# A change to a kernel

A Trainium2 kernel in Tile. Each change is traced through the code before it is run; then its result is given, and at the end why.

## The inputs

From the reference program:

~~~python
D_MODEL = 2048
BATCH = 1
SEQ = 512
DEPTH = 1
CHUNK = 64
PLE_DIM = 256
EPS = 1e-6
A_HEADS = 8
A_HEAD_DIM = 128
A_WIDTH = A_HEADS * A_HEAD_DIM
IDX_HEADS = 16
IDX_DIM = 64
TOPK_MAX = 256
R_HEADS = 8
R_KEY_DIM = 128
R_VAL_DIM = 128
R_WIDTH = R_HEADS * R_VAL_DIM
ROPE_BASE = 10000.0
N_BUCKETS = 32
MAX_DISTANCE = 128
SPLITS = (A_WIDTH, A_WIDTH, A_WIDTH, A_WIDTH,
          IDX_HEADS * IDX_DIM, IDX_DIM, IDX_HEADS,
          R_HEADS * R_KEY_DIM, R_HEADS * R_KEY_DIM,
          R_WIDTH, R_WIDTH,
          D_MODEL, D_MODEL)
IN_WIDTH = int(sum(SPLITS))
SPLIT_POINTS = tuple(int(s) for s in np.cumsum(SPLITS)[:-1])
kernel_name = 'hybrid_dsa_retention_gated_block'
_drawn_inputs = setup_inputs
def setup_inputs(seed: int = 0) -> dict:
    key = jax.random.key(seed)
    ks = jax.random.split(key, 14)
    f32 = jnp.float32
    x = jax.random.normal(ks[0], (BATCH, SEQ, D_MODEL), f32)
    p = jax.random.normal(ks[1], (DEPTH, BATCH, SEQ, PLE_DIM), f32)
    offsets = jax.random.randint(ks[2], (BATCH, 1), 0, 64) * CHUNK
    positions = (offsets + jnp.arange(SEQ)[None, :]).astype(jnp.int32)
    w_in = jax.random.normal(ks[3], (DEPTH, D_MODEL, IN_WIDTH), f32) * D_MODEL ** -0.5
    norm_gain = 1.0 + 0.02 * jax.random.normal(ks[4], (DEPTH, D_MODEL), f32)
    w_a_out = jax.random.normal(ks[5], (DEPTH, A_WIDTH, D_MODEL), f32) * A_WIDTH ** -0.5
    w_b_out = jax.random.normal(ks[6], (DEPTH, R_WIDTH, D_MODEL), f32) * R_WIDTH ** -0.5
    w_o = jax.random.normal(ks[7], (DEPTH, D_MODEL, D_MODEL), f32) * D_MODEL ** -0.5
    ret_gn_gain = 1.0 + 0.02 * jax.random.normal(ks[8], (DEPTH, R_WIDTH), f32)
    w_ple = jax.random.normal(ks[9], (DEPTH, PLE_DIM, D_MODEL), f32) * PLE_DIM ** -0.5
    w_ple_gate = jax.random.normal(ks[10], (DEPTH, D_MODEL, D_MODEL), f32) * D_MODEL ** -0.5
    rel_bias = 0.5 * jax.random.normal(ks[11], (N_BUCKETS, A_HEADS), f32)
    final_gain = 1.0 + 0.02 * jax.random.normal(ks[12], (D_MODEL,), f32)
    return {'x': x, 'p': p, 'positions': positions, 'w_in': w_in, 'norm_gain': norm_gain,
            'w_a_out': w_a_out, 'w_b_out': w_b_out, 'w_o': w_o, 'ret_gn_gain': ret_gn_gain,
            'w_ple': w_ple, 'w_ple_gate': w_ple_gate, 'rel_bias': rel_bias,
            'final_gain': final_gain}
def setup_inputs(seed=0):
    import zlib
    import numpy as np
    out = dict(_drawn_inputs(seed))
    spreads = {}
    factors = {'norm_gain': 4.383, 'ret_gn_gain': 8.0, 'rel_bias': 3.247, 'final_gain': 2.908}
    for name, (base, spread) in spreads.items():
        noise = np.random.default_rng([zlib.crc32(name.encode()), seed]).standard_normal(out[name].shape)
        drawn = base * np.exp(spread * noise) if base else spread * noise
        out[name] = __import__('jax').numpy.asarray(drawn.astype(out[name].dtype))
    for name, factor in factors.items():
        out[name] = (out[name] * factor).astype(out[name].dtype)
    return out
~~~

## The kernel

This version passes the check below. Parts that the changes do not touch are left out, as marked.

~~~python
import collections
import contextlib
import heapq
import math
import concourse.bass as bass
import concourse.tile as tile
from concourse import mybir
F32 = mybir.dt.float32
F32R = mybir.dt.float32r
BF = mybir.dt.bfloat16
F16 = mybir.dt.float16
I32 = mybir.dt.int32
AF = mybir.ActivationFunctionType
OP = mybir.AluOpType
L = 512
D = 2048
KT = D // 128
NH = 8
NT = L // 128
EPS = 1e-6
NEG = -1e30
TOFF = [0, 128, 384, 768]
JOFF = [0, 512, 1024]
IOFF = [0, 0, 256, 640]
TWO_PI_INV = 1.0 / (2.0 * math.pi)
ROUND = 12582912.0
PI_A, PI_B = 6.25, 0.03125
# ... lines 28 to 34 stand in the diff
    with contextlib.ExitStack() as ctx:
        cp = ctx.enter_context(tc.tile_pool(name="consts", bufs=1))
        up = ctx.enter_context(tc.tile_pool(name="slots", bufs=U_BUFS))
        bp = ctx.enter_context(tc.tile_pool(name="big", bufs=BIG_BUFS))
        wp = ctx.enter_context(tc.tile_pool(name="weights", bufs=W_BUFS))
        sm = ctx.enter_context(tc.tile_pool(name="small", bufs=8))
        pp = ctx.enter_context(tc.tile_pool(name="psum", bufs=8, space=bass.MemoryType.PSUM))
        dp = ctx.enter_context(tc.tile_pool(name="dram", bufs=1, space=bass.MemoryType.DRAM))
        if MANUAL:
            ctx.enter_context(tc.manual_schedule())
        def U(name, dt=F32):
            return up.tile([128, L], dt, name=name, tag="u")
        def B(name, dt=F32):
            return bp.tile([128, 1280], dt, name=name, tag="b")
        def P(name):
            return pp.tile([128, L], F32, name=name, tag="p")
        def S(name, n):
            return sm.tile([128, n], F32, name=name, tag=f"s{n}")
        def tok(t):
            return slice(128 * t, 128 * t + 128)
        raws = []
        units = []
        loaded = {}
        raw_tiles = {}
        unfinished = {}
        state = {"raw": 0, "split": 0, "rate": BG_RATE, "hold": False, "owed": False}
        in_raws, in_big, added = set(), set(), set()
        def raw(src, k0, nk, cols, plus=None):
            raws.append((src, k0, nk, cols, plus))
            return len(raws) - 1
        def block(src, chunks, cols=128):
            ids, k0 = [], 0
            for nk in chunks:
                ids.append(len(units))
                units.append((raw(src, k0, nk, cols), None, nk, cols))
                k0 += nk
            return ids
        def block_pair(s1, s2):
            b11, b12, b21, b22 = (s1, 0), (s2, 0), (s1, 8), (s2, 8)
            first = len(units)
# ... lines 75 to 78 left out
            return list(range(first, first + 7))
        def block_wide_pair(s1, s2):
            ks = range(0, 8, 2)
            t = [raw(s2, k, 2, 512, (s2, k + 8)) for k in ks]
            w11, w21, w22 = ([raw(s, k + o, 2, 512) for k in ks] for s, o in ((s1, 0), (s1, 8), (s2, 8)))
            s = [raw(s1, k, 2, 512, (s2, k)) for k in ks]
            in_big.update(t)
            first = len(units)
            for r, plus in ((t, (s1, 0)), (w11, None), (w21, None), (w22, None), (t, (s1, 8)), (t, None), (s, None)):
                units.extend((r[n], plus and (plus[0], plus[1] + k), 2, 512) for n, k in enumerate(ks))
            return [list(range(i, i + 4)) for i in range(first, first + 28, 4)]
        def view(t, nk, cols):
            return t.rearrange("p a c -> p (a c)")[:, 0:nk * cols].rearrange("p (a c) -> p a c", c=cols)
        def add_block(r, b):
            src, k0 = b
            _, _, nk, cols, _ = raws[r]
            pool.dma_start(out=view(raw_tiles[r], nk, cols), in_=src[:, k0:k0 + nk, :], accum_op=OP.add)
        def load_to(n):
            need = max((u[0] for u in units[:n]), default=-1) + 1
            while state["raw"] < need:
                i = state["raw"]
                src, k0, nk, cols, plus = raws[i]
                if nk * cols <= L and i < 4:
                    t = U("wraw4").rearrange("p (a c) -> p a c", c=128)
                elif i in in_big:
                    t = B("wt").rearrange("p (a c) -> p a c", c=128)
                else:
                    t = wp.tile([128, 8, 128], F32, name="wraw", tag="wraw", bufs=RAW_BUFS)
                sp.dma_start(view(t, nk, cols), src[:, k0:k0 + nk, :])
                raw_tiles[i] = t
                if plus is not None:
                    later(12 if i in in_big else 0, lambda i=i, plus=plus: add_block(i, plus))
                state["raw"] += 1
        def split_to(n, lag=1):
            while state["split"] < min(n, len(units)):
                i = state["split"]
                load_to(i + 1)
                r, plus, nk, cols = units[i]
                if r in unfinished:
                    unfinished[r]()
                raw = view(raw_tiles[r], nk, cols)
                if i in in_raws:
                    t = wp.tile([128, 2, 512], F32R, name="whl", tag="wraw", bufs=RAW_BUFS)
                    h, l = t[:, 0:1], t[:, 1:2]
                elif nk * cols == L:
                    h, l = (U(n, F32R).rearrange("p (a c) -> p a c", c=cols) for n in ("wh4", "wl4"))
                else:
                    h, l = (view(wp.tile([128, 8, 128], F32R, name=n, tag=n), nk, cols) for n in ("wh", "wl"))
                act.activation(h, raw, AF.Copy)
                def rest(r=r, plus=plus, l=l, raw=raw, h=h):
                    if unfinished.pop(r, None) is None:
                        return
                    dve.tensor_sub(l, raw, h.bitcast(F32))
                    if isinstance(plus, int):
                        dve.tensor_add(raw, raw, view(raw_tiles[plus], nk, cols))
                    elif plus is not None:
                        later(ADD_LAG if r in in_big and r not in added else 0, lambda: add_block(r, plus))
                        added.add(r)
                unfinished[r] = rest
                later(lag, rest)
                loaded[i] = (h, l)
                state["split"] += 1
        todo = collections.deque()
        bg = collections.deque()
        soon = []
        tick = [0, 0]
        def later(n, f):
            if n <= 0:
                return f()
            tick[1] += 1
            heapq.heappush(soon, (tick[0] + n, tick[1], f))
        def step():
            tick[0] += 1
            while soon and soon[0][0] <= tick[0]:
                heapq.heappop(soon)[2]()
# ... lines 154 to 160 stand in the diff
        def drain():
            while todo or soon:
                step()
        def ksteps(ids):
            return [(i, k) for i in ids for k in range(units[i][2])]
        def gemms(jobs, ahead=None, order=None, each=None):
            pss = [P(j[4]) for j in jobs]
            seqs = [ksteps(j[0]) for j in jobs]
            late = order is not None
            order = order or range(len(seqs[0]))
            for s in order:
                for ps, seq, (_, w, parts, c, _) in zip(pss, seqs, jobs):
                    i, k = seq[s]
                    if k == 0:
                        split_to(i + (ahead or AHEAD) - (late and s > 0))
                        load_to(i + AHEAD + LOADS)
                    h, l = loaded[i]
                    a, b = parts[s][0][:, c], parts[s][1][:, c]
                    o = ps[:w.stop - w.start, c]
                    pe.matmul(o, h[:, k, w], a, start=(s == order[0]), stop=False)
                    pe.matmul(o, h[:, k, w], b, start=False, stop=False)
                    pe.matmul(o, l[:, k, w], a, start=False, stop=(s == order[-1]))
                    step()
                if each is not None:
                    each(s)
            return pss
        ALL = slice(0, L)
        def gemm(ids, parts, name, c=ALL, order=None):
            return gemms([(ids, slice(0, 128), parts, c, name)], order=order)[0]
        LO, HI = slice(0, 256), slice(256, 512)
        PRODUCTS = ("s3", "a11", "a12", "s4", "s2", "a22", "s1")
        RUNS = [(n, part) for part, ns in enumerate(((0, 1), (0, 1), (2, 3), (2, 3, 4), (4, 5), (5, 6), (6,)))
# ... lines 193 to 196 left out
        def gemm_pair(ids, X, done, late=False):
            p, v, q, r = (P("ps_" + n) for n in ("p", "v", "q", "r"))
            E = {}
            def copy(n, src):
                E[n] = U(n)
                act.activation(E[n], src, AF.Copy)
# ... lines 203 to 206 left out
            def last():
# ... lines 208 to 224 left out
            for at, (n, part, ks) in enumerate(runs):
                at = max(at - 4, 0) if late else at
                i, o = ids[n], banks[n]
                if at in SPLIT_AT and not (late and at == 2):
                    split_to(ids[0] + SPLIT_AT[at], 5 if at == 2 else 1)
                if at in LOAD_AT:
                    load_to(ids[LOAD_AT.index(at)] + AHEAD + LOADS)
                w, c = loaded[i][part], (ALL, LO)[part]
                first = ended[n] == 0
                for k in ks:
                    ended[n] += 1
                    pe.matmul(o[:, c], w[:, k], X[PRODUCTS[n]][k][:, c], start=(n < 4 and first and k == 0),
                              stop=(ended[n] == 16), skip_group_check=True)
                    count += 1
                    if count % 2 == 0:
                        step()
                if ended[n] == 16 and n in after:
                    after[n]()
        def combos(lo, hi, name, keep=None):
            X = {n: [None] * 8 for n in PRODUCTS}
            T = {}
            def parts(n, k, src, sign=1.0):
                t = U(name + n, F32R)
                act.activation(t[:, LO], src, AF.Copy, scale=sign)
                if sign > 0:
                    dve.tensor_sub(t[:, HI], src, t[:, LO].bitcast(F32))
                else:
                    dve.scalar_tensor_tensor(t[:, HI], src, sign, t[:, LO].bitcast(F32), op0=OP.mult, op1=OP.subtract)
# ... lines 253 to 255 left out
                else:
                    later(6, lambda: sp.dma_start(dst, t.bitcast(F32)))
# ... lines 258 to 264 left out
            def one(k, i):
# ... lines 266 to 268 left out
                elif i == 1:
                    sums(k)
                    parts("s3", k, T[k][1][:, LO])
                elif i == 2:
                    parts("s1", k, T[k][0][:, LO])
                    parts("s2", k, T[k][0][:, HI])
                else:
                    parts("s4", k, T.pop(k)[1][:, HI])
                    parts("a22", k, hi(k)[:, HI])
            return X, one
        X_STEPS = 4
# ... lines 280 to 289 stand in the diff
            for n in (2 * h, 2 * h + 1):
                g, m = ((GB, 2 * n), (GA, 2 * n - 16))[n >= 8]
                u_g.append(block_pair(col(g, m), col(g, m + 1)))
        u_rz = [block_pair(col(RZ, m), col(RZ, m + 1)) for m in range(0, NH, 2)]
        u_qk = [block_pair(col(AQ, h), col(AK, h)) for h in range(NH)]
        u_az = [block_pair(col(AZ, h), col(AZ, h + 1)) for h in range(0, NH, 2)]
        u_wb = [block(w_b[m], (8,)) for m in range(16)]
        PAIRED = [m + 8 * i for m in range(8) for i in range(2)]
        u_wa = {m: block(w_a[m], (8,)) for m in PAIRED}
        u_d = [block_pair(w_o[m], w_o[m + 8]) for m in range(8)]
        u_p = [block(w_ple[:, 8 * q:8 * q + 8], (8,)) for q in range(MF // 4)]
        u_e = [block(w_gate[m], K8) for m in range(MF)]
        u_t = block(w_gt[0], (2,) * 3 + (1,) * 10, 512), block(w_pt[0], (1, 1), 512)
        in_raws.update(u_t[0][3:3 + IN_RAWS])
        g_sb = cp.tile([128, 40], F32, name="g_sb")
        act.dma_start(g_sb, gains)
# ... lines 306 to 312 stand in the diff
                sp.dma_start(t, xT[:, k, :])
                xs.append(t)
            elif k % 2 == 0:
                t = B("xk2")
                sp.dma_start(t[:, 0:1024].rearrange("p (a c) -> p a c", a=2), xT[:, k:k + 2, :])
                xs += [t[:, 0:512], t[:, 512:1024]]
        cs = cp.tile([128, 130], F32, name="cs")
        ident, invf, halfpi = cs[:, 0:128], cs[:, 128:129], cs[:, 129:130]
# ... lines 321 to 329 left out
        hparts = []
        acc = [None, None]
        def rms_acc(src, k, c=ALL):
            sq = U("sq")
            act.activation(sq[:, c], src, AF.Square)
            i = k % 2
            if acc[i] is None:
                acc[i] = sq
            else:
                (pool, dve)[i].tensor_add(acc[i][:, c], acc[i][:, c], sq[:, c])
        wact = cp.tile([128, 16], F32, name="wact")
        act.activation(wact, mhalf, AF.Copy)
        ps_w = P("ps_warm")
# ... lines 343 to 345 left out
        def x_split(k):
            h = U("hh", F32R)
            l = U("hl", F32R)
            act.activation(h, xs[k], AF.Copy, scale=ng[:, k:k + 1])
            dve.scalar_tensor_tensor(l, xs[k], ng[:, k:k + 1], h.bitcast(F32), op0=OP.mult, op1=OP.subtract)
            hparts.append((h, l))
        def rstd_nat(name, ts=range(NT)):
            ps = P("ps_ms")
            for t in ts:
                pe.matmul(ps[:, t:t + 1], acc[0][:, tok(t)], ones[:, 0:1], start=True, stop=True)
            r = cp.tile([128, NT], F32, name=name)
            c = slice(ts[0], ts[-1] + 1)
            dve.tensor_scalar(r[:, c], ps[:, c], 1.0 / D, EPS, op0=OP.mult, op1=OP.add)
            pool.tensor_tensor(r[:, c], r[:, c], mhalf[:, c], op=OP.pow)
            return r
        def bcast(r, name, ts=range(NT)):
            ps = P("ps_bc")
            for t in ts:
                pe.matmul(ps[:, tok(t)], r[:, t:t + 1].to_broadcast([128, 128]), ident, start=True, stop=True)
            o = U(name)
            c = slice(128 * ts[0], 128 * ts[-1] + 128)
            act.activation(o[:, c], ps[:, c], AF.Copy)
            return o, ps
        x_split(0)
        split_to(1)
        step()
        x_split(1)
        split_to(2)
        step()
        sp.dma_start(cs, cst)
        sp.dma_start(pos_i, posb)
        sp.dma_start(posq_i, posq)
        sp.dma_start(tb, tab)
# ... lines 379 to 391 stand in the diff
            act.activation(ta[0:64, 128:], ps[0:64, 128:], AF.Copy)
            act.activation(tz[64:128, 128:], ps[64:128, 128:], AF.Copy)
            dve.tensor_sub(ta[64:128, 128:], ps[0:64, 128:], ta[0:64, 128:].bitcast(F32))
# ... lines 395 to 404 stand in the diff
            R["nat"] = rstd_nat("r_nat")
            acc[0] = acc[1] = None
            r2w = cp.tile([128, NT], F32, name="r2w")
# ... lines 408 to 426 stand in the diff
            dve.tensor_scalar(krs, kmv.rearrange("p (t c) -> p t c", c=2)[:, :, 1], EPS, None, op0=OP.add)
            pool.tensor_tensor(krs, krs, mhalf[:, 0:NT], op=OP.pow)
            R["k"] = kn, kmv, krs
        def f_keys2():
            kn, kmv, krs = R["k"]
            kd = U("kd")
            for t in range(NT):
                c = slice(128 * t, 128 * t + 64)
                for s in range(2):
                    dve.tensor_scalar(kd[:, 128 * t + 64 * s:128 * t + 64 * s + 64], kn[:, c],
                                      kmv[:, 2 * t:2 * t + 1], krs[:, t:t + 1], op0=OP.subtract, op1=OP.mult)
            R["kd"] = kd
        def f_keys3():
            ps = P("ps_kT")
            for t in range(NT):
                pe.transpose(ps[:, tok(t)], R["kd"][:, tok(t)], ident)
            ikh = U("ikh", F32R)
            ikl = U("ikl", F32R)
            act.activation(ikh, ps, AF.Copy)
            dve.tensor_sub(ikl, ps, ikh.bitcast(F32))
            R["ik"] = ikh, ikl
# ... lines 448 to 451 left out
        def f_bcast():
            R["b"] = bcast(R["nat"], "r_b")[0]
        def f_pos():
            rel_i = U("rel_i", I32)
            pool.tensor_tensor(rel_i, pos_i, pos_i[:, 0:1].to_broadcast([128, L]), op=OP.subtract)
# ... lines 457 to 459 left out
            dve.tensor_scalar(thr, thr, tb[:, 64:65], -1.0, op0=OP.add, op1=OP.mult)
            dl = R["dl"] = cp.tile([128, 32], F32, name="dl")
            dve.scalar_tensor_tensor(dl, tb[:, 32:64], tb[:, 65:66], tb[:, 0:32], op0=OP.mult, op1=OP.add)
            da = U("da")[:, 0:32]
            dve.scalar_tensor_tensor(da, dl, -1.0, dl, op0=OP.mult, op1=OP.max)
            d8 = R["d8"] = S("d8", 8)
            dve.max(d8, da)
        def f_table1():
            R["pd"] = P("ps_d")
            pe.matmul(R["pd"][:, 0:128], R["d8"][:, 0:1].to_broadcast([128, 128]), ident, start=True, stop=True)
        def f_table2():
            d8, dl = R["d8"], R["dl"]
            dve.max(d8, R["pd"][:, 0:128])
# ... lines 473 to 476 left out
            dve.tensor_scalar(up_to.bitcast(I32), e.bitcast(I32), -1.0, 268.0 * 2 ** 23, op0=OP.mult, op1=OP.add)
            dve.tensor_scalar(d_back.bitcast(I32), e.bitcast(I32), 1.0, -15.0 * 2 ** 23, op0=OP.mult, op1=OP.add)
            dve.tensor_scalar(dl, dl, up_to, None, op0=OP.mult)
# ... lines 480 to 482 left out
        def f_rope1():
            ang = U("ang")
            dve.tensor_copy(ang, pos_i)
            dve.tensor_scalar(ang, ang, invf, None, op0=OP.mult)
            kk = U("kk")
            dve.tensor_scalar(kk, ang, TWO_PI_INV, ROUND, op0=OP.mult, op1=OP.add)
            dve.tensor_scalar(kk, kk, ROUND, None, op0=OP.subtract)
            R["ang"], R["kk"] = ang, kk
        def f_turns(i):
            ang = R["ang"]
            for c in (PI_A, PI_B, PI_C, PI_D)[2 * i:2 * i + 2]:
                dve.scalar_tensor_tensor(ang, R["kk"], -c, ang, op0=OP.mult, op1=OP.add)
            if i:
                dve.tensor_scalar(ang, ang, PI_CLAMP, -PI_CLAMP, op0=OP.min, op1=OP.max)
        def f_rope2():
            ang = R["ang"]
            st = U("st")
            act.activation(st, ang, AF.Sin)
            dve.scalar_tensor_tensor(ang, ang, -1.0, ang, op0=OP.mult, op1=OP.max)
            ct = U("ct")
            act.activation(ct, ang, AF.Sin, scale=-1.0, bias=halfpi)
# ... lines 504 to 510 stand in the diff
        later(96, f_rope1)
        later(104, lambda: f_turns(0))
        later(112, lambda: f_turns(1))
        later(120, f_rope2)
        def index_score(n, lhsT, t):
            ikh, ikl = R["ik"]
            ln = 128 * (t + 1)
            ps = P("ps_is")
            q = lhsT[:, tok(t)]
# ... lines 520 to 523 left out
            if n == 0 and t == 1:
                R["isc"] = B("isc")
            a = R["isc"][:, IOFF[t]:IOFF[t] + ln]
            if n == 0:
                dve.tensor_scalar(a, rl[:, :ln], wq[:, t, n:n + 1], None, op0=OP.mult)
            else:
                dve.scalar_tensor_tensor(a, rl[:, :ln], wq[:, t, n:n + 1], a, op0=OP.mult, op1=OP.add)
        def index_tile(m, ix):
            if m > 1:
                todo.extend(N3)
            for s in range(2):
                for t in range(1, NT):
                    todo.append(lambda s=s, t=t: index_score(2 * m + s, ix[s], t))
        x_away = [(n, k) for k in range(X_AWAY) for n in PRODUCTS[4:]]
        hd = dp.tile([len(x_away), 128, L], F32, name="hd")
        x_at = {nk: hd[i] for i, nk in enumerate(x_away)}
        xn = {}
        def xn_load(k):
            for i in (k, k + 8):
                xn[i] = U("xn")
                sp.dma_start(xn[i], xT[:, i, :])
        def xn_norm(k):
            for i in (k, k + 8):
                dve.scalar_tensor_tensor(xn[i], xn[i], ng[:, i:i + 1], R["b"], op0=OP.mult, op1=OP.mult)
        Xh, h_step = combos(lambda k: xn[k], lambda k: xn[k + 8], "h", lambda n, k: x_at.get((n, k)))
        def x_steps(k):
# ... lines 550 to 556 stand in the diff
        mneg = cp.tile([128, 1280], BF, name="mneg")
        def f_masks():
            for t in range(1, NT):
                o = IOFF[t] + 128 * t + 64
                dve.memset(R["isc"][0:64, o:o + 64], -3.2e38)
            dve.memset(mneg[:, 0:128], 0.0)
            dve.memset(mneg[0:64, 64:128], NEG)
        todo.append(f_masks)
        state["rate"] = BG_RATES[0]
        def topk_round(t, last):
            a = R["isc"][:, IOFF[t]:IOFF[t] + 128 * (t + 1)]
# ... lines 568 to 570 left out
            if last:
                dve.tensor_scalar(mneg[:, TOFF[t]:TOFF[t] + 128 * (t + 1)], a, -3.3e38, NEG,
                                  op0=OP.is_gt, op1=OP.mult)
        scr = dp.tile([NH, 128, 1280], F32, name="scr")
# ... lines 575 to 582 left out
        def bias_mm(b):
# ... lines 584 to 586 left out
            ps = P("ps_bias")
# ... lines 588 to 594 left out
        def bias_out(b, ps):
# ... lines 596 to 598 left out
            act.activation(e[:, :ln * len(gs)], ps[:, :ln * len(gs)], AF.Copy, scale=d_back)
            for n, g in enumerate(gs):
                dst = bass.AP(tensor=scr.tensor, offset=scr.offset + 16 * (g % 8) * 1280 + TOFF[t],
                              ap=[[1280, 16], [128 * 1280, NH], [1, ln]])
                later(14 + 4 * n, lambda dst=dst, n=n: pool.dma_start(out=dst, in_=e[:, ln * n:ln * n + ln]))
# ... lines 604 to 606 left out
        rounds = [lambda r=r, t=t: topk_round(t, r == 15) for r in range(16) for t in range(1, NT)]
        bg.append(lambda: xn_load(0))
        for k in range(8):
            bg.extend(x_steps(k))
        bg.extend([lambda: None] * 3)
        bg.extend(rounds)
        bg.append(lambda: state.update(rate=BG_RATES[3]))
        banks = [(t, tuple(range(8 * t + g, 8 * t + g + n))) for t, n in reversed(tuple(enumerate((4, 2, 1, 1))))
                 for g in range(0, 8, n)]
        for n in range(0, len(banks), 2):
            two = banks[n:n + 2]
            bg.extend([lambda b=b, i=i: bias_mask(b, i) for b in two for i in range(4 * len(b[1]))])
            bg.append(lambda two=two: later(6, lambda: bias_banks(two)))
        def split(src, name, lag=0):
            h = U(name + "h", F32R)
            l = U(name + "l", F32R)
            later(lag, lambda: act.activation(h, src, AF.Copy))
            later(lag and lag + 1, lambda: dve.tensor_sub(l, src, h.bitcast(F32)))
# ... lines 625 to 629 left out
        def values(ids, name, each=lambda s: None):
            pss = [P("ps_vn") for _ in range(NT)]
            seq = ksteps(ids)
            for s, (i, k) in enumerate(seq):
                if k == 0:
                    split_to(i + AHEAD)
                    load_to(i + AHEAD + LOADS)
# ... lines 637 to 662 stand in the diff
                E[i] = o
                b = U("rb")
                act.activation(b[0:64, :], o[64:128, :], AF.Copy)
                act.activation(b[64:128, :], o[0:64, :], AF.Copy)
                later(3, lambda: dve.tensor_mul(o, o, ct))
                later(5, lambda: dve.tensor_mul(b, b, st))
                later(7, lambda: dve.tensor_add(o, o, b))
                if i:
                    for n, f in steps:
                        later(n, f)
# ... lines 673 to 677 left out
            def scores():
                ps = E["ps"] = P("ps_rs")
                for t in range(NT):
                    pe.matmul(ps[:, tok(t)], E[1][:, tok(t)], E[0][:, tok(t)], start=True, stop=True)
            def decay():
                at = E["at"] = U("at")
                dve.tensor_mul(at.rearrange("p (t q) -> p t q", t=NT), E["ps"].rearrange("p (t q) -> p t q", t=NT),
                               dect[:, None, 0:128].to_broadcast([128, NT, 128]))
            def turn(src, n):
                ps = P("ps_t")
                for t in range(n):
                    pe.transpose(ps[:, tok(t)], src[:, tok(t)], ident)
                return ps[:, 0:128 * n]
            def keys(i):
                if i == 0:
                    E["pk"] = turn(E[1], 3)
                else:
                    E["kn"] = U("kn")
                    act.activation(E["kn"][:, 0:384], E["pk"], AF.Copy, scale=dect[:, 256:257])
            def states(i):
                if i == 0:
                    ps = E["ps"] = P("ps_kv")
                    for t in range(3):
                        pe.matmul(ps[:, tok(t)], E["kn"][:, tok(t)], rv[:, tok(t)], start=True, stop=True)
                elif i == 1:
                    E["s"] = U("state")
                    act.activation(E["s"][:, 0:128], E["ps"][:, 0:128], AF.Copy)
                else:
                    for t in (1, 2):
                        dve.scalar_tensor_tensor(E["s"][:, tok(t)], E["s"][:, tok(t - 1)], g128, E["ps"][:, tok(t)],
                                                 op0=OP.mult, op1=OP.add)
            def values_out(t):
                if t == 0:
                    E["py"] = P("ps_y")
                    E["st"] = S("gst", 24)
                    E["mv"] = S("gmv", 8)
                o = E["py"][:, tok(t)]
                pe.matmul(o, E["at"][:, tok(t)], rv[:, tok(t)], start=True, stop=(t == 0))
                if t:
                    pe.matmul(o, E["qt"][:, tok(t - 1)], E["s"][:, tok(t - 1)], start=False, stop=True)
            def norm():
                st, mv, py = E["st"], E["mv"], E["py"]
                for t in range(NT):
                    dve.bn_stats(st[:, 6 * t:6 * t + 6], py[:, tok(t)])
                for t in range(NT):
# ... lines 723 to 725 left out
                pool.tensor_tensor(rs, rs, mhalf[:, 0:NT], op=OP.pow)
                E["rs"] = rs
            def scale():
                mv, rs = E["mv"], E["rs"]
                yn = U("yn")
                for t in range(NT):
                    dve.tensor_scalar(yn[:, tok(t)], E["py"][:, tok(t)], mv[:, 2 * t:2 * t + 1], rs[:, t:t + 1],
                                      op0=OP.subtract, op1=OP.mult)
                E["yn"] = yn
            def back(i):
                if i == 0:
                    E["pt"] = turn(E["yn"], NT)
                else:
                    E["yT"] = U("yT")
                    act.activation(E["yT"], E["pt"], AF.Copy, scale=gn[:, h:h + 1])
                    later(2, lambda: sp.dma_start(yd[h], E["yT"]))
            steps = [(9, queries), (24, scores), (24, lambda: keys(0)), (28, decay), (29, lambda: keys(1))]
            steps += [(n, lambda i=i: states(i)) for i, n in enumerate((39, 41, 43))]
            steps += [(51, lambda t=t: values_out(t)) for t in range(NT)]
            steps += [(57, norm), (70, scale), (90, lambda: back(0)), (94, lambda: back(1))]
            return rotate
        x_wanted = collections.deque(x_away)
        def x_load(s):
            if s in X_BACK:
                n, k = x_wanted.popleft()
                Xh[n][k] = U("h" + n, F32R)
# ... lines 752 to 758 stand in the diff
                (pool if big and j % 2 else act).dma_start(out=vd[i, j], in_=v)
            if big and t < NT - 1:
                b = B("avhl", F32R)
                a, l, h = b[:, 0:L].bitcast(F32), b[:, 0:L], b[:, L:2 * L]
            else:
                a = U("av")
            f(a, x, y)
            if t == NT - 1:
                return later(lags[2], lambda: store(6, a))
            if not big:
                h, l = U("avh", F32R), U("avl", F32R)
            later(lags[0], lambda: act.activation(h, a, AF.Copy))
            later(lags[1], lambda: dve.tensor_sub(l, a, h.bitcast(F32)))
            later(lags[2], lambda: store(2 * t, h.bitcast(F32)))
            later(lags[2] + 4, lambda: store(2 * t + 1, l.bitcast(F32)))
        def values_pair(ids):
            banks = {}
            E = {}
            def copy(n, b):
                E[n] = [U(n) for _ in range(2)]
                for j in range(2):
                    act.activation(E[n][j], banks[b][j], AF.Copy)
            def out(f, b, n, i, half, at=(0, 0), *rest):
                for j in range(2):
                    later(at[j], lambda j=j: value_out(i, 2 * half + j, f, banks[b][j], E[n][j], *(rest or ((2, 3, 10),))))
            def last():
# ... lines 785 to 787 left out
            after = {
# ... lines 789 to 793 left out
                6: last,
            }
            for n, b in enumerate("vpqrpvp"):
                if b not in banks:
                    banks[b] = [P("ps_v" + b) for _ in range(2)]
                seq = ksteps(ids[n])
                for s, (i, k) in enumerate(seq):
                    if k == 0:
                        split_to(i + AHEAD)
                        load_to(i + AHEAD + LOADS)
                    x_load(KT + 8 * n + s)
                    h, l = loaded[i]
                    x = Xh[PRODUCTS[n]][s]
                    for j in range(2):
                        a, c = x[:, tok(j)], x[:, tok(2 + j)]
# ... lines 809 to 864 left out
        def attention_head(h):
            hc = slice(128 * (h % 4), 128 * (h % 4) + 128)
# ... lines 867 to 1033 left out
        todo.extend([lambda k=k: r_split(k) for k in R_ORDER])
# ... lines 1035 to 1092 left out
        todo.extend([lambda j=j: residual(MF + j) for j in range(4)])
        todo.extend([None] * 6 + [b_sum] + [None] * 5 + [b_rms, None, None, turn_r])
        def wide(ids, parts, pss, ms, natural):
            seq = ksteps(ids)
            for s, (i, k) in enumerate(seq):
# ... lines 1098 to 1103 left out
                first, last = s == 0, s == len(seq) - 1
# ... lines 1105 to 1140 left out
        def a_out(m):
# ... lines 1142 to 1145 left out
            elif m % 2:
                t = ypair[m // 2][:, 0:2 * L].rearrange("p (a c) -> p a c", a=2)
                o = out[:, m - 1:m + 1, :] if m < MF else out_a[:, m - MF - 1:m - MF + 1, :]
                sp.dma_start(o, t[:, :, A])
        todo.extend([None] * 4 + [a_rms, None, a_bc])
        todo.extend([lambda m=m: (a_out(m), a_out(m + 1)) for m in range(0, 16, 2)])
        pg, pw = P("ps_tg"), [P("ps_tw") for _ in range(2)]
# ... lines 1153 to 1157 left out
        split_to(len(units))
        for c, o in zip((LO, HI), pw):
            for n, (i, k) in enumerate(seq):
                h, l = loaded[i]
# ... lines 1162 to 1165 left out
                step()
        drain()
        pns = [P("ps_yn") for _ in range(MF // 4)]
        for m in range(MF):
            pe.transpose(pns[m // 4][:, tok(m % 4)], ys[m][:, C3], ident)
        sq = U("sq")
        for i, c in enumerate((LO, HI)):
# ... lines 1173 to 1176 left out
        dve.scalar_tensor_tensor(e, r3[:, 0:1], 1.0 / D, e, op0=OP.mult, op1=OP.add)
        rms, rl = cp.tile([128, 1], F32, name="rms"), cp.tile([128, 1], F32, name="rl")
        act.activation(rms, r3[:, 1:2], AF.Sqrt, scale=1.0 / D, bias=e)
# ... lines 1180 to 1183 left out
        act.activation(s, s, AF.Copy, scale=rl)
        sp.dma_start(out_b[:, MF * 128:], s)
        for q in range(MF // 4):
            o = U("yo")
            if q == 1:
                act.activation(o, pns[q], AF.Copy, scale=rl)
# ... lines 1190 to 1195 stand in the diff
W_BUFS = 3
RAW_BUFS = 7
IN_RAWS = 2
AHEAD = 3
LOADS = 5
BG_RATE = 4
BG_RATES = (2, 5, 40, 7, 7)
ADD_LAG = 24
X_AWAY = 4
# ... lines 1205 to 1210 stand in the diff
ROW = [15, 14, 13, 12, 11, 10, 9, 8, 7, 6, 5, 4, 3, 2, 1, 0,
       17, 18, 19, 20, 21, 22, 23, 24, 25, 26, 27, 28, 29, 30, 31]
def _layout(x, p, positions, w_in, norm_gain, w_a_out, w_b_out, w_o, ret_gn_gain,
            w_ple, w_ple_gate, rel_bias, final_gain):
    import numpy as np
    f32 = np.float32
    def tiles(w, c=128):
        k, n = w.shape
        return np.ascontiguousarray(w.reshape(k // 128, 128, n // c, c).transpose(2, 1, 0, 3))
    def chans(v):
        return v.reshape(-1, 128).T
    w = np.asarray(w_in)[0]
    o = {}
    o["xT"] = np.ascontiguousarray(np.asarray(x)[0].T.reshape(KT, 128, L).transpose(1, 0, 2))
    o["pT"] = np.ascontiguousarray(np.asarray(p)[0, 0].T.reshape(2, 128, L).transpose(1, 0, 2))
    pos = np.asarray(positions)[0]
    o["posb"] = np.ascontiguousarray(np.broadcast_to(pos[None, :], (128, L)))
# ... lines 1228 to 1236 stand in the diff
    o["w_ple"] = np.ascontiguousarray(
        np.asarray(w_ple)[0].reshape(2, 128, 16, 128).transpose(1, 2, 0, 3).reshape(128, 32, 128))
    o["w_gate"] = tiles(np.asarray(w_ple_gate)[0])
    o["w_gt"] = tiles(np.asarray(w_ple_gate)[0][:, 1536:], 512)
    o["w_pt"] = tiles(np.asarray(w_ple)[0][:, 1536:], 512)
    o["fgb"] = np.ascontiguousarray(np.broadcast_to(np.asarray(final_gain)[None, 1536:], (128, 512)))
    tab = np.asarray(rel_bias)
    t = np.zeros((128, 66), f32)
# ... lines 1245 to 1251 left out
    o["gains"] = np.ascontiguousarray(np.concatenate(
        [chans(np.asarray(norm_gain)[0]), chans(np.asarray(final_gain)), chans(np.asarray(ret_gn_gain)[0])], axis=1))
    c = np.zeros((128, 130), f32)
    c[:, :128] = np.eye(128)
    c[:, 128] = np.tile((10000.0 ** (-np.arange(64) / 64.0)).astype(f32), 2)
    c[:, 129] = math.pi / 2
    o["cst"] = c
    s = np.arange(128)[:, None]
    q = np.arange(128)[None, :]
    dec = np.zeros((128, NH, 257))
    for h in range(NH):
        g = math.log(1.0 - 2.0 ** (-5.0 - h))
        dec[:, h, :128] = np.where(q // 64 >= s // 64, np.exp(g * np.abs(q - s)), 0.0) * 128.0 ** -0.5
        dec[:, h, 128:256] = np.exp(g * (q + 1.0))
        dec[:, h, 256] = np.exp(g * (127.0 - s[:, 0])) * 128.0 ** -0.5
# ... lines 1267 to 1269 left out
def _assemble(y, ya, yb):
    import numpy as np
    def rows(t):
        return t.transpose(2, 1, 0).reshape(t.shape[2], -1)
    return np.concatenate([np.concatenate([rows(y), rows(ya)], axis=1), yb])[None]
def kernel(**inputs):
    import numpy as np
# ... lines 1277 to 1284 left out
    with tile.TileContext(nc) as tc:
        block_kernel(tc, *args)
    r = run_bass_kernel_spmd(nc, [arrays], core_ids=[0])
    return _assemble(*(np.asarray(r.results[0][n]) for n in OUTS))
~~~

## The check

Each version is built for the chip and then run in the instruction-level simulator with its race detector on. The run must end, and the outputs must be finite and agree with the reference within bounds. A version can fail by a data race, a semaphore race, a deadlock, NaN or inf, wrong values, a read of memory that it has not written, or a refusal by the build. The simulator fills memory that was never written with NaN and refuses most reads of bytes that still belong to an earlier tile. Tile gives a tile its slot at its first write; tiles of one tag take their slots in the order in which the code first writes them, while other ready work may be reordered; a deadlock over slots is found when the kernel is built.

## Change 1, to the kernel above

~~~diff
--- before.py
+++ after.py
@@ -28,7 +28,7 @@
 PI_C = 0.00193500518798828125
 PI_D = 2.0 * math.pi - PI_A - PI_B - PI_C
 PI_CLAMP = 3.1415925
-def block_kernel(tc, xT, pT, posb, posq, w_in, w_v, w_ik, w_a, w_b, w_o, w_ple, w_gate,
+def block_kernel(tc, xT, pT, posb, posq, w_in, w_v, w_r, w_ik, w_a, w_b, w_o, w_ple, w_gate,
                  w_gt, w_pt, fgb, tab, gains, cst, dec, out, out_a, out_b):
     nc = tc.nc
     pe, dve, act, pool, sp = nc.tensor, nc.vector, nc.scalar, nc.gpsimd, nc.sync
@@ -154,7 +154,7 @@
             f = todo.popleft() if todo else None
             if f is not None:
                 f()
-            elif bg and (tick[0] % state["rate"] == 0 or state["owed"]):
+            elif bg and ((tick[0] + PHASE) % state["rate"] == 0 or state["owed"]):
                 state["owed"] = state["hold"]
                 if not state["hold"]:
                     bg.popleft()()
@@ -280,10 +280,10 @@
         K8 = (8, 8)
         col = lambda g, m: w_in[g + m]
         AQ, AK, AZ, IQ, RQ, RK, RZ, GA, GB = 0, 8, 16, 24, 32, 40, 48, 56, 72
-        u_ik = block(w_ik, (1,) * 4 + (2,) * 6, 464)
+        u_ik = block(w_ik, (1,) * KT, 640)
         u_iq = [None] * 3 + [block(col(IQ, m), K8) for m in range(3, 8)]
-        u_rv = [block(w_v[i], (2,) * 8, 512) for i in range(2)]
-        u_av = block_wide_pair(w_v[2], w_v[3])
+        u_rv = [block(w_r[i], (2,) * 8, RV[2] - RV[1]) for i in range(2)]
+        u_av = block_wide_pair(w_v[0], w_v[1])
         u_r, u_g = [], []
         for h in range(NH):
             u_r.append(block_pair(col(RQ, h), col(RK, h)))
@@ -306,7 +306,7 @@
         ng, fg, gn = g_sb[:, 0:16], g_sb[:, 16:32], g_sb[:, 32:40]
         xs = []
         for k in range(KT):
-            if k in (1, 2, 3, 4, 5, 7, 9, 11, 13, 15):
+            if k:
                 load_to(state["raw"] + 1)
             if k < 10:
                 t = U("xk")
@@ -379,13 +379,31 @@
         for k in range(2, KT):
             todo.append(lambda k=k: x_split(k))
             if k == 2:
-                todo.extend([None] * 3)
+                todo.extend([None] * 6)
             else:
-                todo.extend([None, None if k % 2 else lambda k=k: rms_acc(xs[k // 2 - 2], k // 2 - 2)] + [None] * (k < 6))
+                todo.extend([None, None if k % 2 else lambda k=k: rms_acc(xs[k // 2 - 2], k // 2 - 2)]
+                            + [None] * (4 if k < 6 else 2))
         for k in range(6, KT):
             todo.extend([lambda k=k: rms_acc(xs[k], k), None])
-        ps_ikw, *ps_iqs = gemms([(u_ik, slice(0, 80), hparts, ALL, "ps_ikw")]
-                                 + [(u_ik, slice(a, a + 128), hparts, slice(128, L), "ps_iq") for a in (80, 208, 336)], 2)
+        ps_n, ps_iqs = [P("ps_vn") for _ in range(NT)], [P("ps_iq") for _ in range(3)]
+        N0 = 80 + RV[1]
+        for s, i in enumerate(u_ik):
+            split_to(i + 2)
+            load_to(i + AHEAD + LOADS)
+            (h, l), (a, b) = loaded[i], hparts[s]
+            first, last = s == 0, s == KT - 1
+            for t in range(NT):
+                o = ps_n[t][:, 0:N0]
+                pe.matmul(o, a[:, tok(t)], h[:, 0, 0:N0], start=first, stop=False)
+                pe.matmul(o, b[:, tok(t)], h[:, 0, 0:N0], start=False, stop=False)
+                pe.matmul(o, a[:, tok(t)], l[:, 0, 0:N0], start=False, stop=last)
+                step()
+            for j in range(3):
+                o, c, w = ps_iqs[j][:, 128:], slice(128, L), slice(N0 + 128 * j, N0 + 128 * j + 128)
+                pe.matmul(o, h[:, 0, w], a[:, c], start=first, stop=False)
+                pe.matmul(o, h[:, 0, w], b[:, c], start=False, stop=False)
+                pe.matmul(o, l[:, 0, w], a[:, c], start=False, stop=last)
+                step()
         def iq_split(ps):
             ta = U("ta", F32R)
             tz = U("tz", F32R)
@@ -395,10 +413,12 @@
             dve.tensor_sub(tz[0:64, 128:], ps[64:128, 128:], tz[64:128, 128:].bitcast(F32))
             return ta, tz
         R = {}
-        kraw = U("kraw")
-        act.activation(kraw[:80, :], ps_ikw[:80, :], AF.Copy)
-        ix = [iq_split(ps) for ps in ps_iqs[0:2]] + [[]]
-        later(12, lambda i=ix[2]: i.extend(iq_split(ps_iqs[2])))
+        raw_n = [U("raw_n").rearrange("p (a c) -> p a c", a=2) for _ in range(2)]
+        ix3 = [[] for _ in range(3)]
+        for t in range(NT):
+            later(2 + 2 * t, lambda t=t: act.activation(raw_n[t // 2][:, t % 2, 0:N0], ps_n[t][:, 0:N0], AF.Copy))
+        for j in range(3):
+            later(10 + 4 * j, lambda j=j: ix3[j].extend(iq_split(ps_iqs[j])))
         def f_sum():
             dve.tensor_add(acc[0], acc[0], acc[1])
         def f_rnat():
@@ -408,19 +428,22 @@
             dve.tensor_mul(r2w, R["nat"], R["nat"])
             dve.tensor_scalar(r2w, r2w, 2.0 ** -5, None, op0=OP.mult)
             R["r2w"] = r2w
+        rd = dp.tile([NT, 128, 1024], F32, name="rd")
+        def values_keep(src, t, i, at):
+            n = RV[i + 1] - RV[i]
+            v = U("rv")
+            act.activation(v[:, 0:n], src[:, at:at + n], AF.Copy, scale=R["nat"][:, t:t + 1])
+            act.dma_start(rd[t, :, RV[i]:RV[i + 1]], v[:, 0:n])
         wq = cp.tile([128, NT, 16], F32, name="wq")
         def f_keys1():
-            ps = P("ps_kn")
-            for t in range(NT):
-                pe.transpose(ps[:, 128 * t:128 * t + 80], kraw[:80, tok(t)], ident[:80, :80])
             kn = U("kn")
             kst = S("kst", 24)
             kmv = S("kmv", 8)
             for t in range(NT):
                 c = slice(128 * t, 128 * t + 64)
-                dve.tensor_scalar(kn[:, c], ps[:, c], R["nat"][:, t:t + 1], None, op0=OP.mult)
-                dve.tensor_scalar(wq[:, t, :], ps[:, 128 * t + 64:128 * t + 80], R["r2w"][:, t:t + 1], None,
-                                  op0=OP.mult)
+                ps = raw_n[t // 2][:, t % 2]
+                dve.tensor_scalar(kn[:, c], ps[:, 0:64], R["nat"][:, t:t + 1], None, op0=OP.mult)
+                dve.tensor_scalar(wq[:, t, :], ps[:, 64:80], R["r2w"][:, t:t + 1], None, op0=OP.mult)
                 dve.bn_stats(kst[:, 6 * t:6 * t + 6], kn[:, c])
                 dve.bn_aggr(kmv[:, 2 * t:2 * t + 2], kst[:, 6 * t:6 * t + 6])
             krs = S("krs", 4)
@@ -504,7 +527,7 @@
             dve.tensor_scalar(st[0:64, :], st[0:64, :], -1.0, None, op0=OP.mult)
             R["ct"], R["st"] = ct, st
         N3 = [None] * 3
-        todo.extend(N3 * 2 + [f_sum] + N3 * 3 + [f_rnat] + N3 * 3 + [f_bcast, None, f_keys1] + N3 * 3 + [f_keys2] + N3 * 2 + [f_keys3] + N3 * 2)
+        todo.extend(N3 * 2 + [f_sum] + N3 * 3 + [f_rnat] + N3 * 3 + [f_bcast, None, f_keys1] + [lambda t=t: values_keep(raw_n[t // 2][:, t % 2], t, 0, 80) for t in range(NT)] + [None] * 5 + [f_keys2] + N3 * 2 + [f_keys3] + N3 * 2)
         later(80, f_pos)
         later(88, f_table1)
         later(92, f_table2)
@@ -550,7 +573,7 @@
             load = [lambda: xn_load(k + 1)] if k < 7 else []
             return load + [lambda: xn_norm(k)] + [lambda i=i: h_step(k, i) for i in range(X_STEPS)]
         for m in range(3):
-            index_tile(m, ix[m])
+            index_tile(m, ix3[m])
         for m in range(3, 8):
             ix = iq_split(gemm(u_iq[m], hparts, "ps_iq", slice(128, L)))
             index_tile(m, ix)
@@ -637,26 +660,22 @@
                 h, l = loaded[i]
                 a, b = hparts[s]
                 for t in range(NT):
-                    pe.matmul(pss[t], a[:, tok(t)], h[:, k], start=(s == 0), stop=False)
-                    pe.matmul(pss[t], a[:, tok(t)], l[:, k], start=False, stop=False)
-                    pe.matmul(pss[t], b[:, tok(t)], h[:, k], start=False, stop=(s == KT - 1))
+                    o = pss[t][:, 0:RV[2] - RV[1]]
+                    pe.matmul(o, a[:, tok(t)], h[:, k], start=(s == 0), stop=False)
+                    pe.matmul(o, a[:, tok(t)], l[:, k], start=False, stop=False)
+                    pe.matmul(o, b[:, tok(t)], h[:, k], start=False, stop=(s == KT - 1))
                     step()
                 each(s)
             return pss
-        def normal(ps, name, t, dt=F32):
-            v = U(name, dt)
-            act.activation(v, ps, AF.Copy, scale=R["nat"][:, t:t + 1])
-            return v
         yd, bd, zd, qd, kd = (dp.tile([NH, 128, L], F32, name=n) for n in ("yd", "bd", "zd", "qd", "kd"))
         vd = dp.tile([2, 7, 128, L], F32, name="vd")
-        rd = dp.tile([2, NT, 128, L], F32, name="rd")
         def retention(h):
-            hc = slice(128 * (h % 4), 128 * (h % 4) + 128)
+            hc = slice(128 * h, 128 * h + 128)
             g128 = (1.0 - 2.0 ** (-5.0 - h)) ** 128
             dect, rv = U("dect"), U("rvh")
             later(24, lambda: sp.dma_start(dect[:, 0:257], dec[:, h, :]))
             later(32, lambda: sp.dma_start(rv.rearrange("p (t c) -> p t c", t=NT),
-                                           rd[h // 4, :, :, hc].rearrange("t p c -> p t c")))
+                                           rd[:, :, hc].rearrange("t p c -> p t c")))
             ct, st = R["ct"], R["st"]
             E = {}
             def rotate(i, o):
@@ -752,7 +771,7 @@
                 sp.dma_start(Xh[n][k].bitcast(F32), x_at[n, k])
         for i in range(2):
             for t, ps in enumerate(values(u_rv[i], "rv", x_load if i else lambda s: None)):
-                later(3 * t, lambda i=i, t=t, ps=ps: act.dma_start(rd[i, t], normal(ps, "rv", t)))
+                later(3 * t, lambda i=i, t=t, ps=ps: values_keep(ps, t, i + 1, 0))
         state["rate"] = BG_RATES[1]
         def value_out(i, t, f, x, y, lags, big=False):
             def store(j, v):
@@ -1190,6 +1209,7 @@
             else:
                 dve.tensor_scalar(o, pns[q], rl, None, op0=OP.mult)
             (sp, act, sp)[q].dma_start(out_b[:, L * q:L * q + L], o)
+RV = (0, 176, 600, 1024)
 MF = 12
 U_BUFS = 69
 BIG_BUFS = 5
@@ -1205,6 +1225,7 @@
 X_BACK = (4, 6, 8, 10, 12, 14, 22, 24, 26, 28, 30, 32)
 HEAD = 13
 WARM = 10
+PHASE = -48
 MANUAL = True
 THR = [None, -90, -63, -45, -31, -22, -15, -11, -7, -6, -5, -4, -3, -2, -1, 0,
        1, 2, 3, 4, 5, 6, 7, 8, 12, 16, 23, 32, 46, 64, 91]
@@ -1228,9 +1249,9 @@
     o["posq"] = np.ascontiguousarray(np.repeat(pos.reshape(128, 4).T, 32, axis=0))
     o["w_in"] = np.concatenate([tiles(w[:, a:b]) for a, b in
                                 ((0, 2048), (3072, 5120), (5200, 7248), (8272, 13392))])
-    o["w_v"] = np.concatenate([tiles(w[:, a:a + 1024], 512) for a in (7248, 2048)])
-    o["w_ik"] = np.ascontiguousarray(
-        np.concatenate([w[:, 5120:5200], w[:, 4096:4480]], axis=1).reshape(KT, 128, 464).transpose(1, 0, 2))
+    o["w_v"] = tiles(w[:, 2048:3072], 512)
+    o["w_r"] = tiles(w[:, 7248 + RV[1]:7248 + 1024], RV[2] - RV[1])
+    o["w_ik"] = tiles(np.concatenate([w[:, 5120:5200], w[:, 7248:7248 + RV[1]], w[:, 4096:4480]], axis=1), 640)[0]
     o["w_a"] = tiles(np.asarray(w_a_out)[0])
     o["w_b"] = tiles(np.asarray(w_b_out)[0])
     o["w_o"] = tiles(np.asarray(w_o)[0])
~~~

### Trace

1. The diff, hunk by hunk.
 - Signature: `w_r` added.
 - `step`: background test gains `PHASE`.
 - Units: `u_ik` becomes 16 units of 640 columns, `u_rv` reads `w_r` in 424-column blocks, `u_av` reads `w_v[0]`, `w_v[1]`.
 - x loop: a weight load at every k from 1 (tag `wraw`, 7 slots).
 - First GEMM: explicit loop, 4 `ps_n` and 3 `ps_iq` banks, new todo pacing.
 - Evacuation: `raw_n` tiles (tag `u`), `ix3` lists filled late.
 - `values_keep`, `rd` as [4,128,1024]; `f_keys1` reads `raw_n`.
 - todo list: four `values_keep` entries.
 - `index_tile` takes `ix3[m]`.
 - `values` writes 424 columns; `normal` removed; retention reads `rd[:, :, hc]`.
 - `RV`, `PHASE`, host layout.

2. Layout. `RV = (0,176,600,1024)`. `w_ik` holds 80 + 176 + 384 = 640 columns, and `tiles(..., 640)[0]` is [128,16,640], matching `src[:, k0:k0+nk, :]`. `w_r` holds 848 columns, two tiles of 424, each [128,16,424]. `w_v` now starts at the former index 2, and `u_av` uses 0 and 1. The dictionary order w_v, w_r, w_ik equals the signature's order; how `args` is formed is left out.

3. Weight tiles. 640 exceeds L = 512, so raws go to `wraw` rather than to U, and splits to `wh`/`wl`, where `view` takes 640 of 1024. For `w_r`, 2*424 = 848 also fits. Neither size equals L, so the `wh4` branch is not taken.

4. Do the splits stay ahead? Units 0 and 1 are split before the loop, with a step after each. At s, `split_to(i + 2)` splits unit s+1, and its `rest` runs at the next step. At s = 1 unit 1's low part is already written. At s = 15 unit 16 is split, a 1024-column u_iq block. Three slots of `wh` and `wl` cover units s, s+1 and the one being released.

5. Are `hparts[s]` present? Each s makes 7 steps. x_split(2) runs at step 0, then 3, 4, 5 at steps 7, 14, 21, then 6 at 28, 7 at 33, 10 at 48, 14 at 68, 15 at 73. Use of s = 2 begins at 14, s = 6 at 42, s = 15 at 105, so every entry precedes its use. The queue holds 78 + 20 = 98 entries against 112 steps, so the squares end inside the loop, before `f_sum`.

6. Can the early loads deadlock? The x loop issues raws 0 to 14, and `wraw` has 7 slots. Raw 7, at k = 8, needs raw 0's slot, released by unit 0's split and `rest`, which the code writes later. The sync queue then holds xk8 behind raw 7. ACT needs for unit 0 raw 0 and, ahead of it, x_split(0) on xs[0], both earlier on the sync queue. Raw 8 needs unit 1, likewise.

7. The later ones: raw 9 at k = 10 needs unit 2, split at s = 1, with hparts up to 2. xs[10] comes after raw 9, and x_split(10) is at s = 6. Raw 11 needs unit 4 (s = 3), x_split(12) is at s = 8. Raw 13 needs unit 6 (s = 5), x_split(14) is at s = 9. Raw 14 needs unit 7 (s = 6). Raw 15 is requested at i = 8 and takes raw 8's slot, split at s = 7. Data dependencies form no cycle, and `cs`, queued behind raw 14, is first needed after the loop in the printed lines.

8. One further question: tag `u` is written in code order, and xk8, xk9 precede x_split(0)'s `hh`. If the sync queue were held rigidly behind raw 7 during the build, `hh` would wait for xk9, xk9 for raw 7, raw 7 for unit 0, and unit 0 on ACT for `hh`. That cycle needs rigid sync issue order under `manual_schedule`. The stated rule lets other ready work move, and xk8 is ready with free U slots. The printed lines do not show which applies, so a risk stays open here without a proven failure.

9. PSUM: `ps_warm`, four `ps_n`, three `ps_iq` make 8 tiles for 8 slots. Each `ps_n` group starts at s = 0 and stops at s = 15 in its own bank, N0 = 256 columns; the three iq groups cover columns 128 to 511. The Trainium skill's PSUM page says `first_mm` clears bits over the whole bank; one open group per bank makes that harmless. The next GEMM reuses the warm bank, and `ps_ms` follows the `ps_n` copies at ticks 2 to 8.

10. Evacuation: `raw_n` is [128,2,256], and N0 = 256 fills each half. Copies run at ticks 2, 4, 6, 8, while `f_rnat` is entry 17 and `f_keys1` entry 29, so the values exist. `ident` is no longer needed for the keys: the tokens already stand on partitions. `wq` reads columns 64 to 79, `values_keep` reads 80 to 255.

11. `ix3`: filled at ticks 10, 14, 18. `index_tile` passes the list, and its lambda indexes `ix[s]` when called, after `f_keys3` near entry 49. No empty list is indexed. `iq_split` writes columns from 128 on, and scores start at t = 1.

12. `rd`: ACT writes 0:176 in todo, then 176:600 and 600:1024 after `values` for i = 0, 1. Retention reads `rd[:, :, 128h:128h+128]`, all written; Tile orders the DRAM tile's accesses. `hc` goes to 1024 at h = 7, in bounds. The old names `normal`, `kraw`, `ps_ikw` have no surviving printed use.

13. Pacing: the loop has 112 steps against the former 64, a difference of 48, and `PHASE = -48` restores the background phase. The todo list keeps its length: 9 empty entries became 4 + 5.

14. SBUF: no pool's buffer count grows, `rd` is in DRAM, and the four early U raws disappear, easing the `u` tag. New matmul operands are F32R in SBUF with outputs of at most one bank; copies read PSUM on ACT, which is legal.

15. Forecast: arithmetic, layouts and lifetimes close. The riskiest new access is raw 7 reusing raw 0's slot ahead of its split in code; steps 6 and 7 close it on data dependencies, with the allocation order of step 8 as the remaining doubt toward a deadlock. A pass is likelier.

Verdict before the run: it passes the check (chance of passing: 62 in 100).

### Result

The version deadlocked.

~~~text
DeadlockException: Deadlock detected!
Tile wraw_109 (needed by I-110, InstDMACopy from kernel.py::107) is waiting for a slot of tag 'wraw' (without tag= or offset=, a tile's tag is its name) of pool 'weights' (bufs=7); all of that tag's slots are held by wraw_101, wraw_105, wraw_81, wraw_85, wraw_89, wraw_93, wraw_97.
If the tiles on a line above must be live at the same time, raise bufs= for their tag or give some of them another tag.
  line 1306, in kernel: with tile.TileContext(nc) as tc:
~~~

## Trying a fix

Step 8 describes this fault and leaves it open: wraw_109 is raw 7, requested at k = 8; wraw_81 to wraw_105 are raws 0 to 6 in all seven slots. The line `if k:` must stop at `RAW_BUFS`; the GEMM's `load_to(i + AHEAD + LOADS)` fetches the rest.

~~~diff
--- before.py
+++ after.py
@@ -307,5 +307,5 @@
         xs = []
         for k in range(KT):
-            if k:
+            if 0 < k <= RAW_BUFS:
                 load_to(state["raw"] + 1)
             if k < 10:
~~~

Seven raws now fill seven slots before any split, and every x load is queued without waiting for a slot. In the GEMM, pass s requests raw s + 7 in raw s's slot, whose split and `rest` are already written: raw 7 follows unit 0's first step. The eight PSUM tiles still fit, and no pool grows. What remains is a second fault hidden by the build's stop, such as the `u` tag's lifetimes across left-out lines; a pass is likelier. Chance of passing: 82 in 100.

The patched version passed the check.

The run confirms that stopping the early requests at `RAW_BUFS` lets the build finish and the check pass; it does not show each link of step 8's cycle, and the patched version was not run on a chip. The patch cures the fault for the check. It gives up the requests for raws 7 to 14 among the x loads, and the GEMM now issues these. The other printed loads need no such mending.

## Why change 1 failed

The rule that decides comes from the check's text: tiles of one tag are first written in code order, so a request beyond `bufs` needs a slot freed by work that does not wait behind that request. Before the change, `i < 4` sent four of the ten early raws to U tiles, and six `wraw` tiles fitted `RAW_BUFS`. With 640 columns, `nk * cols <= L` is false and that protection is gone. The line `if k:` also raises the early requests from ten to fifteen, all of them now in `wraw`.

On a chip. The build stops while the instructions are being ordered, so no program exists and nothing reaches a chip.

The trace in hindsight. Step 6 saw the eighth `wraw` request and closed it: "Raw 7, at k = 8, needs raw 0's slot, released by unit 0's split and `rest`, which the code writes later." It followed the data and the order on sp and ACT, but left out the `u` tag, in which `hh` comes after xk8 and xk9. Step 7 repeated this for the later raws.

Step 8 then drew the likely cycle, but left it as an open risk: "The stated rule lets other ready work move". That rule keeps the first writes of one tag in code order, and `MANUAL = True` with `tc.manual_schedule()` is printed. The forecast of a pass leaned on a reordering that was not shown. Comparing 15 requests with 7 slots, against the original's six, before the first printed release would have shown the danger.

Step 15 kept step 8's doubt and still called a pass likelier. Step 11's "near entry 49" is imprecise: `f_keys3` is entry 46. Step 10's "`ident` is no longer needed for the keys" holds for `f_keys1` alone: `f_keys3` still transposes `kd` with `ident`. Neither slip bears on the deadlock.

To carry over. When a change moves early loads into another tag or adds loads to a preload loop, count that tag's tiles first written before the first release in code order. If they exceed `bufs`, follow the queue and the other tags that the releasing instruction needs.
